# A change to a kernel

A Trainium2 kernel in raw Bass. Each change is traced through the code before it is run; then its result is given, and at the end why.

## The inputs

From the reference program:

~~~python
D_MODEL = 1024
BATCH = 1
SEQ = 256
DEPTH = 1
HEAD_DIM = 64
D_MIX = D_MODEL
MOBA_HEADS = (D_MIX // 2) // HEAD_DIM
NSA_HEADS = (D_MIX // 2) // HEAD_DIM
NSA_KV_GROUPS = 2
MOBA_BLOCK = 256
MOBA_TOPK = 3
MOBA_QCHUNK = 32
NSA_CMP_LEN = 32
NSA_CMP_STRIDE = 16
NSA_CMP_HIDDEN = 256
NSA_SLC_BLOCK = 64
NSA_SLC_TOPN = 16
NSA_WINDOW = 512
NSA_QCHUNK = 64
NSA_N_GATES = 3
REL_BUCKETS = 32
REL_MAX_EXACT = REL_BUCKETS // 2
REL_MAX_DIST = 128
N_BIAS_HEADS = MOBA_HEADS + NSA_HEADS
D_FF = 2816
RMS_EPS = 1e-6
PROJ_SIZES = (MOBA_HEADS * HEAD_DIM,) * 3 + (NSA_HEADS * HEAD_DIM,) + (NSA_KV_GROUPS * HEAD_DIM,) * 6 + (NSA_HEADS * NSA_N_GATES,)
D_IN_PROJ = sum(PROJ_SIZES)
PROJ_SPLITS = tuple(int(s) for s in np.cumsum(PROJ_SIZES)[:-1])
DEPTH_2 = 2
CHUNK = 64
N_MEM = 256
MIX_WIDTH = (D_MODEL * 3) // 4
N_MIX_HEADS = MIX_WIDTH // HEAD_DIM
MEM_WIDTH = D_MODEL - MIX_WIDTH
N_MEM_HEADS = MEM_WIDTH // HEAD_DIM
DECAY_LORA = 64
AAA_LORA = 64
GATE_LORA = 128
def setup_inputs(seed=0):
    out = dict(first_inputs(seed))
    for name, value in second_inputs(seed + 1).items():
        if name != "x":
            out[name + "_2"] = value
    return out
def setup_inputs(seed=0):
    import zlib
    import numpy as np
    out = dict(_drawn_inputs(seed))
    spreads = {}
    factors = {'norm_mix': 2.929,
     'cmp_pos_k': 4.331,
     'norm_ffn2': 2.804,
     'rwkv_w_up_2': 8.0,
     'rwkv_k_k_2': 4.895,
     'rwkv_k_a_2': 2.915,
     'rwkv_lnx_g_2': 8.0,
     'rwkv_lnx_b_2': 8.0}
    for name, (base, spread) in spreads.items():
        noise = np.random.default_rng([zlib.crc32(name.encode()), seed]).standard_normal(out[name].shape)
        drawn = base * np.exp(spread * noise) if base else spread * noise
        out[name] = __import__('jax').numpy.asarray(drawn.astype(out[name].dtype))
    for name, factor in factors.items():
        out[name] = (out[name] * factor).astype(out[name].dtype)
    return out
~~~

## The kernel

This version passes the check below. Parts that the changes do not touch are left out, as marked.

~~~python
import math
from contextlib import ExitStack
import numpy as np
import concourse.bass as bass
from concourse import mybir
F32 = mybir.dt.float32
F32R = mybir.dt.float32r
ALU = mybir.AluOpType
ACT = mybir.ActivationFunctionType
AX = mybir.AxisListType
NT = 256
DM = 1024
NF = 22
NRAW = 4
NHL = 3
UW = 2048
BIG = 1e30
ALPHA = 4.0 ** 0.25
DECAY = math.exp(-0.5)
C_ID, C_TRI, C_KEEP, C_NEG, C_BLK, C_BLK2 = 0, 128, 256, 384, 512, 640
C_MLT, C_MLE, C_LEV, C_SCAN, C_I64, C_ONES, C_FLIP = 642, 706, 770, 1154, 1410, 1474, 1602
C_END = C_FLIP
C_SEL = C_FLIP + 128
C_ALL = C_SEL + 72 + 768
# ... lines 25 to 31 stand in the diff
class Queue:
    def __init__(self, engine, sem):
        self.engine, self.sem, self.n, self.seen, self.last = engine, sem, 0, {}, None
    def wait(self, *toks):
        for t in toks:
            if t is None:
                continue
            if isinstance(t, list):
                self.wait(*t)
                continue
            sem, value = t
            if self.seen.get(id(sem), 0) < value:
                self.seen[id(sem)] = value
                self.engine.wait_ge(sem, value)
    def __call__(self, fn, *toks):
        self.wait(*toks)
# ... lines 48 to 50 left out
    def quiet(self, fn):
        self.last = fn(self.engine)
    def mark(self):
        self.n += 1
        self.last.then_inc(self.sem, 1)
        return (self.sem, self.n)
def program(nc, ctx, ws, cst, vec, base, relx, gains, x_in, mem_in, lora, gup, lnx, w2, out, stop=None, dump=None):
    def sb(name, shape, dt=F32):
# ... lines 59 to 70 left out
    cs = sb("cs", [128, C_END])
    vc = sb("vc", [128, V_END])
    sm = sb("sm", [128, 256])
    AR = sb("AR", [128, 20992])
    P = [ctx.enter_context(nc.psum_tensor(f"P{i}", [128, 512], F32)) for i in range(8)]
    T = Queue(nc.tensor, sem("s_T"))
    V = Queue(nc.vector, sem("s_V"))
    S = Queue(nc.scalar, sem("s_S"))
    G = Queue(nc.gpsimd, sem("s_G"))
    Y = Queue(nc.sync, sem("s_Y"))
    counts, sent = {}, {}
    def dma(q, o, i, s, *toks):
        q.wait(*toks)
        counts[id(s)] = counts.get(id(s), 0) + 16
        q.quiet(lambda e: e.dma_start(o, i).then_inc(s, 16))
# ... lines 86 to 98 left out
    t_load, t_hi, t_lo, t_done = {}, {}, {}, {}
    st = {"dma": 0, "hi": 0, "split": 0, "take": 0}
# ... lines 101 to 113 left out
    def split_hi(v):
        while st["hi"] <= v and st["hi"] < nu:
            u = st["hi"]
            st["hi"] += 1
            if not kinds[u]:
                continue
            i = int(sidx[u])
            slot = i % NHL
            free = t_done[split_units[i - NHL]] if i >= NHL else None
            pump()
            r, h = raw[u % NRAW], whi[slot]
            t_hi[u] = S(lambda e: e.activation(h[:, :], r[:, :], ACT.Copy), t_load[u], free)
    def split(v):
        while st["split"] <= v and st["split"] < nu:
# ... lines 128 to 134 left out
            free = t_done[split_units[i - NHL]] if i >= NHL else None
# ... lines 136 to 139 left out
    def reach(ahead):
        v = st["take"]
        for j in range(v + 1, min(v + ahead + 1, nu)):
            if kinds[j]:
                i = int(sidx[j])
                if i >= NHL and split_units[i - NHL] not in t_done:
                    break
            v = j
        return v
    def take(ahead=2):
        u = st["take"]
        split(u)
        split(reach(ahead))
        st["take"] += 1
        pump()
        if not kinds[u]:
            return u, raw[u % NRAW], None, t_load[u]
        slot = int(sidx[u]) % NHL
        return u, whi[slot], wlo[slot], t_lo[u]
    def done(u, tok):
        t_done[u] = tok
        pump()
    pf = [[] for _ in range(8)]
    ring = {"i": 0, "over": list(range(8))}
    def bank():
        ring["i"] += 1
        b = ring["over"][ring["i"] % len(ring["over"])]
        T.wait(*pf[b])
        pf[b] = []
        return b
    def mm(o, l, r, start=True, stop=True):
        T.quiet(lambda e: e.matmul(o, l, r, start=start, stop=stop, skip_group_check=True))
# ... lines 172 to 175 left out
    def tr(o, i, n=128, base=0):
        T.quiet(lambda e: e.transpose(o, i, cs[base:base + n, C_ID + base:C_ID + base + n]))
# ... lines 178 to 192 left out
    XN = AR[:, 0:2048].rearrange("p (a n) -> p a n", a=2)
    SL = AR[:, 2048:2560].rearrange("p (a n) -> p a n", a=2)
    HF = AR[:, 2560:3072].rearrange("p (a n) -> p a n", a=2)
# ... lines 196 to 209 left out
    def norm_step(t_acc, scale, t_gain):
        t0, tm, t1, t3, toks = {}, {}, {}, {}, []
# ... lines 212 to 224 left out
        for a in range(2):
# ... lines 226 to 233 left out
            t4 = V(lambda e: e.reciprocal(sm[:, 10 + a:11 + a], sm[:, 6 + a:7 + a]), t3)
# ... lines 235 to 243 left out
    xt = {"free": None}
    def turn(src, toks, banks=(4, 5, 6, 7), ks=range(8), by_quarter=True):
        ready, banks, n, last = [[], []], list(banks), 0, []
        ks = list(ks)
        for a in range(2):
            for g in range(0, len(ks), 4):
                kk = ks[g:g + 4]
                need = toks[a][g // 4] if by_quarter else toks[a]
                b = banks[n % len(banks)]
                n += 1
                T.wait(*pf[b], need, k_cst)
                for j, k in enumerate(kk):
                    tr(P[b][:, j * 128:(j + 1) * 128], src(a, k))
                t0 = T.mark()
                last.append(t0)
                w = len(kk) * 128
                pv = P[b][:, 0:w].rearrange("p (k n) -> p k n", k=len(kk))
                oh = xth[:, kk[0]:kk[0] + len(kk), a * 128:(a + 1) * 128]
                ol = xtl[:, kk[0]:kk[0] + len(kk), a * 128:(a + 1) * 128]
                t1 = S(lambda e, pv=pv, oh=oh: e.activation(oh, pv, ACT.Copy), t0, xt["free"])
                t2 = V(lambda e, pv=pv, oh=oh, ol=ol: e.tensor_tensor(ol, pv, oh.bitcast(F32), ALU.subtract), t1, xt["free"])
                pf[b] = [t1, t2]
                ready[g // 4] += [t1, t2]
        return ready, last
    def tiles(t):
        return lambda a, k: t[:, a, k * 128:(k + 1) * 128]
    arena = {"free": []}
    def ffn(t_xt, filler=None):
        lo, sl_free, hf_free, hh_free = {}, {}, {}, {}
        first = {"v": True}
        def gate_up(f):
            u, wh, wl, tw = take()
            b = 4 + f % 3
            T.wait(tw, t_xt[0], *pf[b])
            for s in range(2):
                for k in range(8):
                    if k == 4:
                        T.wait(t_xt[1])
# ... lines 282 to 288 left out
            t2 = V(lambda e: e.tensor_tensor(HF[:, i, :], P[b][:, NT:2 * NT], SL[:, i, :], ALU.mult), t1, hf_free.get(f - 2))
            sl_free[f] = t2
            pf[b] = [t1, t2]
            t3 = S(lambda e: e.activation(hh[:, j, :], HF[:, i, :], ACT.Copy), t2, hh_free.get(f - 3))
            t4 = V(lambda e: e.tensor_tensor(hl[:, j, :], HF[:, i, :], hh[:, j, :].bitcast(F32), ALU.subtract), t3)
# ... lines 294 to 296 left out
        def down(j):
            u, wh, wl, tw = take(2 if j < NF // 2 - 1 else 1)
            T.wait(tw)
            last = j == NF // 2 - 1
            ta = []
# ... lines 302 to 316 left out
        for j in range(NF // 2):
# ... lines 318 to 325 left out
            if filler is not None:
                filler(j)
        arena["free"] = []
        return t
    def residual(t_acc, scale):
        toks = []
        for a in range(2):
            r = []
            for h in range(2):
                xs = x[:, a, h * 512:(h + 1) * 512]
                t = V(lambda e, xs=xs, b=2 * a + h: e.scalar_tensor_tensor(out=xs, in0=P[b][:, :], scalar=scale, in1=xs,
                                                                          op0=ALU.mult, op1=ALU.add), t_acc[a], t_alpha["v"])
# ... lines 338 to 342 left out
    def scale_x(scale, *toks):
        t_alpha["v"] = [G(lambda e, a=a: e.tensor_scalar(x[:, a, :], x[:, a, :], ALPHA / scale, None, ALU.mult), *toks)
                        for a in range(2)]
    def proj_cols(n_units, evac):
        for n in range(n_units):
            u, wh, wl, tw = take()
            b = bank()
            T.wait(tw)
            for s in range(2):
                for k in range(8):
                    c = (s * 8 + k) * 128
                    mm3(P[b][:, s * NT:(s + 1) * NT], wh[:, c:c + 128], wl[:, c:c + 128],
                        xth[:, k, :], xtl[:, k, :], k == 0, k == 7)
            t = T.mark()
            done(u, t)
# ... lines 358 to 364 stand in the diff
            u, wh, wl, tw = take()
            T.wait(tw)
            for k in range(per):
                kk = n * per + k
                for a in range(2):
                    mm3(P[bb[a]][:, 0:width], xth[:, kk, a * 128:(a + 1) * 128], xtl[:, kk, a * 128:(a + 1) * 128],
# ... lines 371 to 396 stand in the diff
        sb_, pb_ = {}, {}
        nL = len(L)
        def wd(u):
            return [(0, 128), (128, 256)] if u["bias"] is not None else [(0, 256), (256, 256)]
        def s0(i):
            u = units[i]
            b = rs[i % len(rs)]
            T.wait(*pf[b], u["need"])
            for a in range(2):
                o, w = wd(u)[a]
                mm(P[b][:, o:o + w], u["q"][:, a * 128:(a + 1) * 128], u["k"][:, 0:w])
            tS[i] = T.mark()
            sb_[i] = b
        def s1(i):
            u, b, r = units[i], sb_[i], i % nL
            ex, tm = [], []
            for a in range(2):
                o, w = wd(u)[a]
                m = mx[:, 4 * (i % 4) + a:4 * (i % 4) + a + 1]
                if u["bias"] is not None:
                    bi = u["bias"][:, 128:256] if a == 0 else u["bias"]
                    tm.append(V(lambda e, o=o, w=w, m=m, bi=bi: e.tensor_tensor_reduce(
                        L[r][:, o:o + w], P[b][:, o:o + w], bi, 1.0, -3e38, ALU.add, ALU.max, m), tS[i], tE.get(i - nL)))
                else:
                    tm.append(V(lambda e, o=o, w=w, m=m: e.tensor_reduce(m, P[b][:, o:o + w], AX.X, ALU.max), tS[i],
# ... lines 422 to 424 left out
            for a in range(2):
                o, w = wd(u)[a]
                src = L[r] if u["bias"] is not None else P[b]
                ex.append(S(lambda e, a=a, o=o, w=w, src=src: e.activation(
                    Pr[r][:, o:o + w], src[:, o:o + w], ACT.Exp, bias=nm[:, a:a + 1], scale=1.0,
# ... lines 430 to 447 left out
        def s3(i):
# ... lines 449 to 451 left out
            if i == 0:
                T.wait(*pf[OB[0]], *pf[OB[1]])
# ... lines 454 to 472 left out
    def run(steps, n=None):
        if n is None:
            for _ in steps:
                pass
        else:
            for _ in range(n):
                next(steps, None)
# ... lines 480 to 482 left out
    CB = AR[:, 20352:20592].rearrange("p (h a n) -> p h a n", h=8, a=2)
# ... lines 484 to 492 left out
    t_xt, t_tr = turn(tiles(XN), t_xn)
# ... lines 494 to 497 left out
    t1 = V(lambda e: e.tensor_copy(VALS, P[b][0:16, :]), t)
    pf[b] = [t1]
    dist = nc.dram_tensor("by_distance", (16, 512), F32).ap()
    t2 = dma(G, dist[:, :], VALS, s_dist[0], t1)
    k_hank = dma(G, HANK, bass.AP(dist.tensor, 0, [[1, 128], [512, 16], [1, 384]]), s_dist[1], t2)
    t_bias = []
    def bias_part(r):
# ... lines 505 to 510 left out
        else:
            for a in range(2):
                c = 159 - 128 * a
                mm(P[7][:, a * 120:(a + 1) * 120], FLIP, HANK[:, 8:16, c:c + 225:16])
            t = T.mark()
            t1 = S(lambda e: e.activation(CB, P[7][:, 0:240].rearrange("p (a h n) -> p h a n", a=2, h=8), ACT.Copy), t)
        pf[7] = [t1]
        t_bias.append(t1)
    t_g = load_gains([1], t_xn)
    t_acc = ffn(t_xt, lambda j: bias_part(j - 2) if j > 1 else None)
    t_x = residual(t_acc, 0.5)
    if stop == "ffn1":
        return dump(locals())
    t_xn = rms(t_x, t_g, t_tr)
    t_xt, t_tr = turn(tiles(XN), t_xn)
    def ar(a, n, s=None):
        v = AR[:, a:a + n]
        return v if s is None else v.rearrange(*s[0], **s[1])
    QA = ar(7168, 1024, (("p (j t) -> p j t",), dict(j=4)))
    KA = ar(8192, 1024, (("p (j t) -> p j t",), dict(j=4)))
    QB = ar(9216, 1024, (("p (j t) -> p j t",), dict(j=4)))
    KS2 = ar(10240, 512, (("p (g t) -> p g t",), dict(g=2)))
    KW2 = ar(10752, 512, (("p (g t) -> p g t",), dict(g=2)))
    VA = ar(11264, 1024, (("p (a c) -> p a c",), dict(a=2)))
    VG = ar(12288, 560, (("p (a c) -> p a c",), dict(a=2)))
    KV = ar(12848, 512, (("p (s t) -> p s t",), dict(s=2)))
    KSW = ar(13360, 512, (("p (s t) -> p s t",), dict(s=2)))
    X2 = ar(13872, 1024, (("p (s g t) -> p s g t",), dict(s=2, g=2)))
    BK = ar(14896, 960, (("p (s l g n) -> p s l g n",), dict(s=2, l=16, g=2)))
    LR = [ar(15856 + 384 * i, 384) for i in range(3)]
    PR = [ar(17008 + 384 * i, 384) for i in range(3)]
    PT = [ar(18160 + 384 * i, 384) for i in range(3)]
    HD = ar(19312, 120, (("p (s m n) -> p s m n",), dict(s=2, m=2)))
    KC2 = ar(19432, 30)
    VC = ar(19464, 128, (("p (g d) -> p g d",), dict(g=2)))
    W2 = ar(19592, 384)
# ... lines 547 to 553 stand in the diff
    CMX = sm[:, 160:176]
    CDEN = sm[:, 176:192]
    RD = sm[:, 192:256]
    k_w2 = dma(G, W2, w2[:, :], s_w2)
    tq = {}
    def copy_to(dst, scale, key, w=2):
        def evac(n, b, t):
            o = dst[:, 2 * n:2 * n + 2, :]
            src = P[b][:, :].rearrange("p (s t) -> p s t", s=2)
            if n % 2 == 0:
                k = S(lambda e: e.activation(o, src, ACT.Copy, scale=scale), t)
            else:
                k = V(lambda e: e.tensor_scalar(o, src, scale, None, ALU.mult), t)
# ... lines 567 to 590 stand in the diff
        t2 = dma(G, dst[0:64, 1, :], KSW[64:128, s, :], s_dup[2 * i + 1], tq["ksw"])
        t3 = G(lambda e, dst=dst, s=s: e.tensor_copy(dst[0:64, 0, :], KSW[0:64, s, :]), tq["ksw"])
        t4 = G(lambda e, dst=dst, s=s: e.tensor_copy(dst[64:128, 1, :], KSW[64:128, s, :]), tq["ksw"])
        dups.append([t1, t2, t3, t4])
    xk = []
    for s in range(2):
        t1 = dma(G, X2[64:128, s, 0, 0:255], KV[0:64, s, 1:256], s_dup[4 + 2 * s], tq["kv"])
        t2 = dma(G, X2[0:64, s, 1, :], KV[64:128, s, :], s_dup[5 + 2 * s], tq["kv"])
        t3 = G(lambda e, s=s: e.tensor_copy(X2[0:64, s, 0, :], KV[0:64, s, :]), tq["kv"])
        t4 = G(lambda e, s=s: e.tensor_copy(X2[64:128, s, 1, 0:255], KV[64:128, s, 1:256]), tq["kv"])
        xk.append([t1, t2, t3, t4])
    t_bk = []
    for s in range(2):
        for g in range(2):
            base_ap = X2[:, s, g, :]
            src = bass.AP(base_ap.tensor, base_ap.offset, [list(base_ap.ap[0]), [2, 16], [16, 15]])
# ... lines 607 to 693 stand in the diff
            o, j, g = 64 * (h % 2), h // 2, h // 4
            if which == 0:
                u = dict(q=QA[o:o + 64, j, :], k=KA[o:o + 64, j, :], v=lambda s, h=h: VA[:, s, h * 64:(h + 1) * 64],
                         bias=BIAS[:, h, :], need=[tq["qa"], tq["ka"], t_bias], needv=tq["va"])
            else:
                kk = (KS2, KW2)[which - 1]
                u = dict(q=QB[o:o + 64, j, :], k=kk[o:o + 64, g, :],
                         v=lambda s, g=g: VG[:, s, (which - 1) * 128 + g * 64:(which - 1) * 128 + g * 64 + 64],
                         bias=BIAS[:, 8 + h, :], need=[tq["qb"], dups[which - 1]], needv=tq["vg"])
# ... lines 703 to 742 stand in the diff
    arena["free"] = [t_tr]
    t_xn = rms(t_x, t_g, t_tr)
    t_xt, t_tr = turn(tiles(XN), t_xn)
    MK = ar(19968, 512, (("p (j m) -> p j m",), dict(j=2)))
    MV = ar(20480, 512, (("p (a c) -> p a c",), dict(a=2)))
    MEM = ar(3072, 2048, (("p (a n) -> p a n",), dict(a=2)))
    k_mem = dma(G, MEM, mem_in.rearrange("(a p) n -> p a n", p=128), s_mem, t_om, t_prev)
    t_g = load_gains([3], t_xn)
    t_acc = ffn(t_xt, lambda j: tq.setdefault("mem", turn(tiles(MEM), [[k_mem] * 2] * 2, (5, 7, 6, 4))) if j == 9 else None)
    t_x = residual(t_acc, 0.5)
    if stop == "ffn2":
        return dump(locals())
    T.wait(tq["mem"][0])
    t_xn = rms(t_x, t_g, t_tr)
    proj_cols(1, lambda n, b, t: tq.setdefault("mk", [S(lambda e: e.activation(
        MK, P[b][:, :].rearrange("p (j m) -> p j m", j=2), ACT.Copy), t)]))
    proj_rows(256, 1, lambda a, b, t: [tq.setdefault(f"mv{a}", S(lambda e: e.activation(
        MV[:, a, :], P[b][:, 0:256], ACT.Copy), t))])
    xt["free"] = t_done[st["take"] - 1]
    t_xt, t_tr = turn(tiles(XN), t_xn)
# ... lines 763 to 765 left out
    arena["free"] = [t_x, t_tr]
    if stop == "mem":
        return dump(locals())
    def mem_attention(MQ, t_mq, ocols, Pm, Tm, t_free, out_, rs, rp):
        us = []
        for h in range(4):
            o = 64 * (h % 2)
            us.append(dict(q=MQ[o:o + 64, h // 2, :], k=MK[o:o + 64, h // 2, :],
                           v=lambda s, h=h: MV[:, s, h * 64:(h + 1) * 64], bias=None,
                           need=[t_mq, tq["mk"]], needv=[tq["mv0"], tq["mv1"]], col=h * 64, slot=h, hold=[t_free]))
        res = []
        for _ in attend(us, Pm, Pm, Tm, MX, DEN, (6, 7), res, rs, rp):
            if not res:
                yield
        tpv, tes = res
        k1 = V(lambda e: e.reciprocal(DEN[:, 0:8], DEN[:, 0:8]), tes)
        for a in range(2):
            cf = DEN[:, 0:8].rearrange("p (h a) -> p a h", a=2)[:, a, :].unsqueeze(2).to_broadcast([128, 4, 64])
# ... lines 784 to 790 left out
    t_acc = ffn(t_xt)
    t_x = norm_step(t_acc, 0.5, t_g)
    t_xt, t_tr = turn(tiles(x), t_x)
# ... lines 794 to 796 left out
    SL_ = [ar(1536 * i, 1536) for i in range(13)]
# ... lines 798 to 802 left out
    GUP, LORA, MQ = gflat[:, 0:768], gflat[:, 768:1536], gflat[:, 1536:2048].rearrange("p (j t) -> p j t", j=2)
    k_gup = dma(G, GUP, gup[:, :], s_gup, t_x)
    k_lora = dma(G, LORA, lora[:, :], s_lora, t_x)
    R, K, VT = pairs(SL_[0]), pairs(SL_[1]), pairs(SL_[7])
    LT = SL_[10].rearrange("p (j t) -> p j t", j=6)
    OM = sm[:, 192:212]
    OKA = sm[:, 212:218]
    WL = sm[:, 112:136]
    BON = sm[:, 136:160]
    t_om = G(lambda e: e.tensor_scalar(OM, vc[:, V_MU:V_MU + 20], -1.0, 1.0, ALU.mult, ALU.add), t_x, k_vec)
    t_oka = G(lambda e: e.tensor_scalar(OKA, vc[:, V_KA:V_KA + 6], -1.0, 1.0, ALU.mult, ALU.add), t_x, k_vec)
    tz = {}
    def shifted(dst, first, n, b, t):
        last, first_ = [], []
        for s in range(2):
            i = 2 * n + s
            d = dst[:, i, :]
            src = P[b][:, s * NT:(s + 1) * NT]
            om = OM[:, first + i:first + i + 1]
            first_.append(S(lambda e: e.activation(d, src, ACT.Copy, scale=om), t, t_om, t_acc))
        for s in range(2):
            i = 2 * n + s
            d = dst[:, i, :]
            src = P[b][:, s * NT:(s + 1) * NT]
# ... lines 827 to 835 left out
    SQ = pairs(SL_[12])
    t_ld, t_a, t_c, t_sq, t_rn = {}, {}, {}, {}, []
    t_mat, t_kr = {}, {}
    KR = AR[:, 8 * 1536:10 * 1536].rearrange("p (j c s t) -> p j c s t", j=6, c=4, s=2)
# ... lines 840 to 854 left out
        t1 = V(lambda e: e.tensor_scalar(NRM[0], P[5][0:12, 0:NT], 1e-24, None, ALU.max), t)
        pf[5] = [t1]
        t2 = S(lambda e: e.activation(NRM[1], NRM[0], ACT.Sqrt), t1)
# ... lines 858 to 871 left out
        pf[b] = [t_rn[-1]]
    def low_rank(j):
        b, b2 = bank(), bank()
# ... lines 875 to 878 left out
        t1 = S(lambda e: e.activation(LD[:, j, :], P[b][:, 0:NT], ACT.Sigmoid, bias=vc[:, V_W0 + j:V_W0 + j + 1]), t)
        t2 = S(lambda e: e.activation(A[:, j, :], P[b2][:, 0:NT], ACT.Sigmoid, bias=vc[:, V_A0 + j:V_A0 + j + 1]), t)
        pf[b], pf[b2] = [t1], [t2]
# ... lines 882 to 884 left out
    def keys(j):
        ka, ok = vc[:, V_KA + j:V_KA + j + 1], OKA[:, j:j + 1]
# ... lines 887 to 889 left out
        t1 = V(lambda e: e.tensor_scalar(TP[:, j, :], A[:, j, :], ka, ok, ALU.mult, ALU.add), t_a[j], t_oka, t_rn)
        t2 = V(lambda e: e.tensor_tensor(K[:, j, :], K[:, j, :], TP[:, j, :], ALU.mult), t1)
        t3 = V(lambda e: e.scalar_tensor_tensor(out=SQ[:, j, :], in0=R[:, j, :], scalar=rk, in1=K[:, j, :],
                                                op0=ALU.mult, op1=ALU.mult), t2, tz[j], t_rn)
        t4 = G(lambda e: e.tensor_tensor(A[:, j, :], A[:, j, :], KK[:, j, :], ALU.mult), t1, t_rn)
        t_k[j], t_sq[j], t_a[j] = t2, t3, t4
    def decayed(j):
        t1 = S(lambda e: e.activation(TP[:, j, :], Cc[:, j, :], ACT.Exp, scale=-1.0), t_c[j], t_k[j])
        t2 = V(lambda e: e.tensor_tensor(A[:, j, :], A[:, j, :], TP[:, j, :], ALU.mult), t1, t_a[j])
        t3 = V(lambda e: e.tensor_tensor(K[:, j, :], K[:, j, :], TP[:, j, :], ALU.mult), t1, t_k[j], t_sq[j])
        t4 = G(lambda e: e.tensor_tensor(LD[:, j, :], Cc[:, j, :], LD[:, j, :], ALU.subtract), t_c[j])
        t5 = S(lambda e: e.activation(Cc[:, j, :], Cc[:, j, :], ACT.Exp), t1, t4)
        t6 = S(lambda e: e.activation(LD[:, j, :], LD[:, j, :], ACT.Exp), t4)
        t7 = V(lambda e: e.tensor_tensor(KR[:, j, :, 1, :], ch(R[:, j, :]), ch(Cc[:, j, :]), ALU.mult), t5, tz[j])
        t8 = V(lambda e: e.tensor_tensor(KR[:, j, :, 0, :], ch(KK[:, j, :]), ch(LD[:, j, :]), ALU.mult), t6, t_rn)
        t9 = G(lambda e: e.tensor_copy(WL[:, 4 * j:4 * j + 4], Cc[:, j, 63:NT:64]), t5)
        t_mat[j] = [t2, t3]
        t_kr[j] = [t7, t8, t9]
    T.wait(t_xt)
# ... lines 909 to 939 left out
    W = [SL_[2][:, 512 * i:512 * i + 512] for i in range(3)] + [SL_[10][:, 512:1024]]
    att = mem_attention(MQ, tq["mq"], [gflat[:, 1536:1792], gflat[:, 1792:2048]], W[0:2], W[2:4], [t_acc], t_memo, [4], [5])
# ... lines 942 to 956 left out
    def by_tokens(src, dst, toks, free=None):
        res = []
# ... lines 959 to 982 left out
    pf[b] = [t_bon]
# ... lines 984 to 986 left out
    AT, CT_, RBT, RKT, X, XT, T1, AM = (blocks(SL_[i]) for i in (5, 6, 7, 12, 10, 11, 4, 1))
    def flat(t):
        return t.rearrange("p q h t -> p (q h) t")
    t_at, t_ct, t_rb, t_rk = {}, {}, {}, {}
# ... lines 991 to 1015 left out
    t_bt, _ = by_tokens(A, Bt, [t_mat[j][0] for j in range(6)], t_kr)
# ... lines 1017 to 1040 left out
        pf[b] = [tx[g]]
# ... lines 1042 to 1093 left out
    for q in range(2):
        bb = [bank(), bank()]
        T.wait(list(t_ct.values()), t_vt)
# ... lines 1097 to 1129 left out
        bb = [bank(), bank()]
# ... lines 1131 to 1135 left out
        t1 = V(lambda e: e.tensor_copy(uu[:, 0:512], P[bb[0]][o:o + 64, :]), t, t_invp)
        t2 = S(lambda e: e.activation(uu[:, 512:768], P[bb[1]][o:o + 64, 0:256], ACT.Copy), t, t_invp)
        pf[bb[0]], pf[bb[1]] = [t1], [t2]
# ... lines 1139 to 1156 left out
        bb = [bank(), bank()]
# ... lines 1158 to 1163 left out
        t1 = S(lambda e: e.activation(ot[:, 0:512], P[bb[0]][o:o + 64, :], ACT.Copy), t, t_invp)
        t2 = S(lambda e: e.activation(ot[:, 512:768], P[bb[1]][o:o + 64, 0:256], ACT.Copy), t, t_invp)
        pf[bb[0]], pf[bb[1]] = [t1], [t2]
        res = [t1, t2]
# ... lines 1168 to 1181 left out
        bb = [bank(), bank()]
# ... lines 1183 to 1186 left out
        k1 = S(lambda e, a=a, bb=bb: e.activation(GK[:, a, 0:512], P[bb[0]][:, :], ACT.Copy), t, t_cvp)
        k2 = V(lambda e, a=a, bb=bb: e.tensor_copy(GK[:, a, 512:768], P[bb[1]][:, 0:256]), t, t_cvp)
        pf[bb[0]], pf[bb[1]] = [k1], [k2]
# ... lines 1190 to 1204 left out
        t1 = V(lambda e, ov=ov, mean=mean: e.tensor_reduce(mean, ov, AX.X, ALU.add), tq["out"], t_memo)
        t2 = V(lambda e, mean=mean: e.tensor_scalar(mean, mean, 1.0 / 64, None, ALU.mult), t1)
        t3 = V(lambda e, ov=ov, mean=mean: e.tensor_tensor(ov, ov, wide(mean), ALU.subtract), t2)
        t4 = S(lambda e, ov=ov, sqv=sqv: e.activation(sqv, ov, ACT.Square), t3, t_or)
        t5 = V(lambda e, sqv=sqv, var=var: e.tensor_reduce(var, sqv, AX.X, ALU.add), t4)
        t6 = V(lambda e, var=var: e.tensor_scalar(var, var, 1.0 / 64, 64e-5, ALU.mult, ALU.add), t5)
        t7 = S(lambda e, var=var: e.activation(var, var, ACT.Sqrt), t6)
        t8 = V(lambda e, var=var: e.reciprocal(var, var), t7)
        t9 = V(lambda e, ov=ov, var=var: e.tensor_tensor(ov, ov, wide(var), ALU.mult), t8)
# ... lines 1214 to 1216 left out
        t_heads.append([V(lambda e, a=a: e.tensor_tensor(OUT[:, a, :], OUT[:, a, :], GK[:, a, :], ALU.mult), t12, t_gk), t_memo])
# ... lines 1218 to 1223 left out
    t_xt, t_tr = turn(heads_tiles, t_heads, by_quarter=False)
    t_g = load_gains([6, 7], t_tr)
    t_acc = out_proj(t_xt)
    t_x = norm_step(t_acc, 1.0, t_g)
    arena["free"] = [t_tr]
    t_xt, t_tr = turn(tiles(x), t_x)
# ... lines 1230 to 1233 left out
    t_acc = ffn(t_xt)
    t_x = norm_step(t_acc, 0.5, t_g)
    t_xt, t_tr = turn(tiles(x), t_x)
# ... lines 1237 to 1240 left out
    t_acc = ffn(t_xt)
    t_x = norm_step(t_acc, 0.5, t_g)
    t_xt, t_tr = turn(tiles(x), t_x)
# ... lines 1244 to 1257 left out
    T.wait(t_xt)
# ... lines 1259 to 1274 left out
        t_m.append(G(lambda e, o=o: e.tensor_scalar(MN[:, o:o + 128], keep, -1.0, None, ALU.mult), t_acc))
        t_m.append(G(lambda e, o=o: e.tensor_copy(MB_[:, o:o + 128], neg), t_acc))
# ... lines 1277 to 1284 left out
    OUT = rows(SL_[10])
# ... lines 1286 to 1297 left out
        t1 = S(lambda e: e.activation(NA[r], NA[r], ACT.Exp, scale=-1.0), tN[h])
        tL[h] = S(lambda e: e.activation(NA[r], NA[r], ACT.Ln, bias=1.0, scale=1.0), t1)
    def st_b(h):
        b, r = 4 + h % 2, h % 3
        t1 = V(lambda e: e.scalar_tensor_tensor(out=LK[r], in0=P[b][:, 0:384], scalar=0.0, in1=NA[r],
                                                op0=ALU.max, op1=ALU.add), tL[h], tE2.get(h - 3))
        pf[b] = [t1]
        tK[h] = V(lambda e: e.tensor_tensor(LK[r], LK[r], MN, ALU.mult), t1, t_m)
        b2 = 6 + h % 2
        T.wait(*pf[b2], tK[h], k_cst)
# ... lines 1308 to 1314 left out
    def st_c(h):
        b2, r = 6 + h % 2, h % 3
# ... lines 1317 to 1340 left out
    for a in range(2):
        k1 = V(lambda e, a=a: e.tensor_copy(OUT[:, a, 0:512], P[OB4[a][0]][:, :]), tP[11], t_acc)
# ... lines 1343 to 1346 left out
    W = [AR[:, 11 * 1536 + 512 * i:11 * 1536 + 512 * i + 512] for i in range(6)]
# ... lines 1348 to 1352 left out
    t_xt, t_tr = turn(heads_tiles, t_heads, by_quarter=False)
    t_g = load_gains([12, 13], t_tr)
    t_acc = out_proj(t_xt)
    t_x = norm_step(t_acc, 1.0, t_g)
    arena["free"] = [t_tr]
    t_xt, t_tr = turn(tiles(x), t_x)
    scale_x(0.5, t_tr)
    t_g = load_gains([14, 15], t_x)
    t_acc = ffn(t_xt)
    t_x = norm_step(t_acc, 0.5, t_g)
    t_out = dma(Y, out.rearrange("(a p) n -> p a n", p=128), x[:, :, :], s_out, t_x)
    Y.wait(t_out, list(sent.values()))
# ... lines 1365 to 1401 left out
def by_rows(w, cols, k0, k1):
    a = w.reshape(8, 128, -1)[k0:k1, :, cols].transpose(1, 0, 2).reshape(128, -1)
    return np.pad(a, ((0, 0), (0, UW - a.shape[1])))
def lay_out(i):
    units = []
    def pair(a, b):
        units.append(np.concatenate([a, b], axis=1))
    def ffn(wg, wu, wd):
        order = [("g", 0), ("g", 1)]
        for j in range(NF // 2):
            if j < NF // 2 - 1:
                order.append(("g", 2 * j + 2))
            order.append(("d", j))
            if j < NF // 2 - 1:
                order.append(("g", 2 * j + 3))
        for kind, n in order:
            if kind == "g":
                cols = slice(128 * n, 128 * n + 128)
                pair(by_cols(wg, cols), by_cols(wu, cols))
            else:
                units.append(wd.reshape(NF // 2, 2, 128, DM)[n].transpose(1, 0, 2).reshape(128, UW))
    def tiles(w, starts):
# ... lines 1424 to 1449 stand in the diff
    units.append(by_rows(w, slice(256, 512), 0, 8))
    ffn(i["ffn1_w_gate_2"][0], i["ffn1_w_up_2"][0], i["ffn1_w_down_2"][0])
    tiles(i["rwkv_w_in_2"][0], [128 * t for t in range(6, 12)] + [2304, 2432] + [128 * t for t in range(6)] + [2560, 2688]
          + [128 * t for t in range(12, 18)])
    square(i["w_out_2"][0])
    ffn(i["ffn2_w_gate_2"][0], i["ffn2_w_up_2"][0], i["ffn2_w_down_2"][0])
    ffn(i["ffn1_w_gate_2"][1], i["ffn1_w_up_2"][1], i["ffn1_w_down_2"][1])
    w = i["sb_w_in_2"][0]
    tiles(w, [128 * t for t in range(12)] + [2304, 2432])
    for k in (0, 4):
        units.append(by_rows(w, slice(1536, 2048), k, k + 4))
    units.append(by_rows(w, slice(2048, 2304), 0, 8))
    square(i["w_out_2"][1])
    ffn(i["ffn2_w_gate_2"][1], i["ffn2_w_up_2"][1], i["ffn2_w_down_2"][1])
    assert len(units) == len(unit_kinds())
    ws = np.stack(units)
# ... lines 1466 to 1497 left out
~~~

## The check

Each version is built for the chip and then run in the instruction-level simulator with its race detector on. The run must end, and the outputs must be finite and agree with the reference within bounds. A version can fail by a data race, a semaphore race, a deadlock, NaN or inf, wrong values, a read of memory that it has not written, or a refusal by the build. The simulator fills memory that was never written with NaN and refuses most reads of bytes that still belong to an earlier tile. The race detector takes semaphore waits and drains, with what follows from them, as order. Queue order serves between TensorE's matmuls and transposes, except in the row-tile case below; on another engine it does not order a compute instruction's write after an earlier compute instruction's read, whatever the distance. It also counts as data races, when nothing orders them, two engines on one PSUM bank and 32-partition quadrant, reads included; two matmuls from different row tiles of one tiling mode into one bank and quadrant; and two Pool instructions in which different Q7 cores both read or both write the same 16 partitions, the cores being counted from each operand's start partition. A wait on an engine's compute instruction covers its earlier compute instructions. Most reads of SBUF or PSUM bytes last written under another tensor's name are refused, padding included.

## Change 1, to the kernel above

~~~diff
--- before.py
+++ after.py
@@ -25,7 +25,7 @@
 V_MU, V_W0, V_A0, V_KK, V_KA, V_RK, V_PK, V_PV, V_END = 0, 20, 26, 32, 38, 44, 50, 66, 82
 def unit_kinds():
     ffn = [True] * 33
-    mixer1 = [True] * 12 + [False] * 4 + [True] * 4
+    mixer1 = [True] * 6 + [True, False] * 4 + [True] * 6
     rwkv = [True] * 11 + [True] * 4
     sb = [True] * 10 + [True] * 4
     return ffn + mixer1 + ffn + [True] * 2 + ffn + rwkv + ffn + ffn + sb + ffn
@@ -358,7 +358,7 @@
             pf[b] = evac(n, b, t)
             if st["take"] < nu:
                 split_hi(reach(2))
-    def proj_rows(width, n_units, evac):
+    def proj_rows(width, n_units, evac, between=None):
         bb = [bank(), bank()]
         per = 8 // n_units
         for n in range(n_units):
@@ -371,26 +371,40 @@
                         wh[:, k * width:(k + 1) * width], wl[:, k * width:(k + 1) * width], kk == 0, kk == 7)
             t = T.mark()
             done(u, t)
+            if between is not None and n < n_units - 1:
+                split_hi(reach(2))
+                between()
         for a in range(2):
             pf[bb[a]] = evac(a, bb[a], t)
-    def out_proj(t_xt):
-        for n in range(4):
-            u, wh, wl, tw = take(2 if n < 3 else 1)
-            T.wait(tw, t_xt)
+    def out_steps(t_xt, order, res):
+        for n in order:
+            last = n == order[-1]
+            u, wh, wl, tw = take(1 if last else 2)
+            T.wait(tw)
             for i, a in ((0, 0), (1, 0), (0, 1), (1, 1)):
                 k = 2 * n + i
+                T.wait(t_xt[k // 4])
                 for h in range(2):
-                    if k == 0:
+                    if (n, i) == (order[0], 0):
                         T.wait(*pf[2 * a + h])
                     c = i * DM + h * 512
                     mm3(P[2 * a + h][:, :], xth[:, k, a * 128:(a + 1) * 128], xtl[:, k, a * 128:(a + 1) * 128],
-                        wh[:, c:c + 512], wl[:, c:c + 512], k == 0, k == 7)
+                        wh[:, c:c + 512], wl[:, c:c + 512], (n, i) == (order[0], 0), last and i == 1)
                 if (i, a) == (1, 0):
                     ta = T.mark()
+                    if not last:
+                        yield
             t = T.mark()
             done(u, t)
-        xt["free"] = t
-        return [ta, t]
+            if last:
+                xt["free"] = t
+                res += [ta, t]
+            yield
+    def out_proj(t_xt):
+        res = []
+        for _ in out_steps(t_xt, (0, 1, 2, 3), res):
+            pass
+        return res
     def attend(units, L, Pr, Pt, mx, den, OB, res, rs, rp):
         n = len(units)
         tS, tE, tT, tC, tPV = {}, {}, {}, {}, {}
@@ -547,7 +561,7 @@
     O = ar(0, 2048, (("p (a n) -> p a n",), dict(a=2)))
     CL = ar(2048, 240, (("p (h a n) -> p h a n",), dict(h=8, a=2)))
     CP = ar(2304, 240, (("p (h a n) -> p h a n",), dict(h=8, a=2)))
-    CT = ar(13872, 2048)
+    CT = ar(13800, 2048)
     MX = sm[:, 32:48]
     DEN = sm[:, 48:112]
     GT = sm[:, 112:160]
@@ -567,24 +581,19 @@
             tq.setdefault(key, []).append(k)
             return [k]
         return evac
-    T.wait(t_xt)
-    proj_cols(2, copy_to(QA, 0.125, "qa"))
-    proj_cols(2, copy_to(KA, 1.0, "ka"))
     def evac_va(a, b, t):
         k = S(lambda e: e.activation(VA[:, a, :], P[b][:, :], ACT.Copy), t)
         tq.setdefault("va", []).append(k)
         return [k]
-    proj_rows(512, 2, evac_va)
-    proj_cols(2, copy_to(QB, 0.125, "qb"))
-    proj_cols(1, copy_to(KV, 1.0, "kv"))
-    proj_cols(1, copy_to(KSW, 1.0, "ksw"))
     def evac_vg(a, b, t):
         k = V(lambda e: e.tensor_copy(VG[:, a, 0:256], P[b][:, 0:256]), t)
         k2 = S(lambda e: e.activation(GT[:, a * 24:(a + 1) * 24], P[b][:, 256:280], ACT.Sigmoid), k)
         tq.setdefault("vg", []).extend([k, k2])
         return [k, k2]
-    proj_rows(280, 2, evac_vg)
-    xt["free"] = t_done[st["take"] - 1]
+    T.wait(t_xt)
+    ring["over"] = [0, 1]
+    proj_cols(1, copy_to(KV, 1.0, "kv"))
+    proj_cols(1, copy_to(KSW, 1.0, "ksw"))
     dups = []
     for i, (dst, s) in enumerate(((KS2, 0), (KW2, 1))):
         t1 = dma(G, dst[64:128, 0, :], KSW[0:64, s, :], s_dup[2 * i], tq["ksw"])
@@ -607,87 +616,115 @@
             pos = vc[:, V_PK + 16 * s:V_PK + 16 * s + 16].unsqueeze(2).to_broadcast([128, 16, 15])
             t_bk.append(V(lambda e, s=s, g=g, src=src, pos=pos: e.tensor_tensor(BK[:, s, :, g, :], src, pos, ALU.add),
                           xk[s], k_vec))
-    t_hd = []
-    for s in range(2):
-        b0, b1 = bank(), bank()
-        bb = [b0, b1]
-        for half in range(2):
-            u, w, _, tw = take()
-            T.wait(tw, t_bk)
-            for l in range(8):
-                lp = half * 8 + l
-                for m in range(2):
-                    mm(P[bb[m]][:, 0:30], w[:, l * 256 + m * 128:l * 256 + m * 128 + 128],
-                       BK[:, s, lp, :, :].rearrange("p g n -> p (g n)"), lp == 0, lp == 15)
+    proj_rows(280, 2, evac_vg)
+    proj_cols(2, copy_to(QB, 0.125, "qb"))
+    HT = ar(2560, 512, (("p (s n) -> p s n",), dict(s=2)))
+    TM = ar(2560, 512)
+    t_hd, t_htp = [], []
+    def compress(s, half):
+        b = 4 + s
+        u, w, _, tw = take()
+        T.wait(tw, t_bk)
+        if half == 0:
+            T.wait(*pf[b])
+        for l in range(8):
+            lp = half * 8 + l
+            mm(P[b][0:30, 0:256], BK[:, s, lp, :, :].rearrange("p g n -> p (g n)"), w[:, l * 256:(l + 1) * 256],
+               lp == 0, lp == 15)
+        t = T.mark()
+        done(u, t)
+        if half == 1:
+            pf[b] = [S(lambda e: e.activation(HT[0:30, s, :], P[b][0:30, 0:256], ACT.Silu), t, t_tr)]
+    def compressed(s):
+        b = 4 + s
+        T.wait(*pf[b])
+        for m in range(2):
+            T.quiet(lambda e: e.transpose(P[b][:, 30 * m:30 * m + 30], HT[0:30, s, 128 * m:128 * m + 128],
+                                          cs[0:30, C_ID:C_ID + 30]))
+        t = T.mark()
+        t_htp.append(t)
+        k = V(lambda e: e.tensor_copy(HD[:, s, :, :], P[b][:, 0:60].rearrange("p (m n) -> p m n", m=2)), t)
+        pf[b] = [k]
+        t_hd.append(k)
+    t_kc, t_ct, t_o = [], [], []
+    def compressed_attention():
+        ring["over"], over = [6, 7], ring["over"]
+        b = bank()
+        T.wait(t_hd, k_w2)
+        for m in range(2):
+            mm(P[b][:, 0:30], W2[:, m * 128:(m + 1) * 128], HD[:, 0, m, :], m == 0, m == 1)
+        for g in range(2):
+            for m in range(2):
+                mm(P[b][0:15, 64 + 64 * g:128 + 64 * g], HD[:, 1, m, g * 15:(g + 1) * 15],
+                   W2[:, 256 + m * 64:256 + (m + 1) * 64], m == 0, m == 1)
+        t = T.mark()
+        t1 = V(lambda e: e.tensor_copy(KC2, P[b][:, 0:30]), t)
+        t2 = V(lambda e: e.tensor_copy(VC[0:15, :, :], P[b][0:15, 64:192].rearrange("p (g d) -> p g d", g=2)), t)
+        pf[b] = [t1, t2]
+        t_kc.extend([t1, t2])
+        ring["over"] = over
+        yield
+        ring["over"] = [6, 7]
+        b2 = [bank(), bank()]
+        T.wait(t_kc, tq["qb"])
+        for h in range(8):
+            o = 64 * (h % 2)
+            for a in range(2):
+                c = (h // 2 * 2 + a) * 15
+                mm(P[b2[h % 2]][:, c:c + 15], QB[o:o + 64, h // 2, a * 128:(a + 1) * 128],
+                   KC2[o:o + 64, 15 * (h // 4):15 * (h // 4) + 15])
+        t = T.mark()
+        t1 = []
+        for i in range(2):
+            t1.append(V(lambda e: e.tensor_tensor(CL[:, i:8:2, :, :],
+                                                  P[b2[i]][:, 0:120].rearrange("p (h a n) -> p h a n", h=4, a=2),
+                                                  CB[:, i:8:2, :, :], ALU.add), t, t_bias, t_tr))
+            pf[b2[i]] = [t1[-1]]
+        ring["over"] = over
+        CLv = CL.rearrange("p h a n -> p (h a) n")
+        CPv = CP.rearrange("p h a n -> p (h a) n")
+        t2 = V(lambda e: e.tensor_reduce(CMX, CLv, AX.X, ALU.max), t1)
+        t3 = V(lambda e: e.tensor_scalar(CMX, CMX, -1e20, None, ALU.max), t2)
+        t4 = V(lambda e: e.tensor_tensor(CLv, CLv, CMX.unsqueeze(2).to_broadcast([128, 16, 15]), ALU.subtract), t3)
+        yield
+        t5 = S(lambda e: e.activation(CPv, CLv, ACT.Exp), t4)
+        t6 = V(lambda e: e.tensor_reduce(CDEN, CPv, AX.X, ALU.add), t5)
+        t7 = V(lambda e: e.tensor_scalar(CDEN, CDEN, 1e-30, None, ALU.max), t6)
+        t8 = V(lambda e: e.reciprocal(CDEN, CDEN), t7)
+        t9 = V(lambda e: e.tensor_tensor(CDEN.rearrange("p (h a) -> p a h", a=2), CDEN.rearrange("p (h a) -> p a h", a=2),
+                                         GTv[:, :, :, 0], ALU.mult), t8, tq["vg"])
+        yield
+        for q4 in range(4):
+            ring["over"] = [6, 7]
+            b = bank()
+            ring["over"] = over
+            T.wait(t5)
+            for j in range(4):
+                i = 4 * q4 + j
+                tr(P[b][0:15, j * 128:(j + 1) * 128], CPv[:, i, :])
             t = T.mark()
-            done(u, t)
-        for m in range(2):
-            k = S(lambda e, s=s, m=m, b=bb[m]: e.activation(HD[:, s, m, :], P[b][:, 0:30], ACT.Silu), t)
-            pf[bb[m]] = [k]
-            t_hd.append(k)
-    b = bank()
-    T.wait(t_hd, k_w2)
-    for m in range(2):
-        mm(P[b][:, 0:30], W2[:, m * 128:(m + 1) * 128], HD[:, 0, m, :], m == 0, m == 1)
-    for g in range(2):
-        for m in range(2):
-            mm(P[b][0:15, 64 + 64 * g:128 + 64 * g], HD[:, 1, m, g * 15:(g + 1) * 15],
-               W2[:, 256 + m * 64:256 + (m + 1) * 64], m == 0, m == 1)
-    t = T.mark()
-    t1 = V(lambda e: e.tensor_copy(KC2, P[b][:, 0:30]), t)
-    t2 = V(lambda e: e.tensor_copy(VC[0:15, :, :], P[b][0:15, 64:192].rearrange("p (g d) -> p g d", g=2)), t)
-    pf[b] = [t1, t2]
-    t_kc = [t1, t2]
-    b2 = [bank(), bank()]
-    T.wait(t_kc, tq["qb"])
-    for h in range(8):
-        o = 64 * (h % 2)
+            t_ct.append(S(lambda e, b=b, q4=q4: e.activation(CT[0:15, q4 * 512:(q4 + 1) * 512], P[b][0:15, :], ACT.Copy), t,
+                          t_w1, dups))
+            pf[b] = [t_ct[-1]]
+            if q4 % 2:
+                yield
+        ring["over"] = [6, 7]
+        ob = [bank(), bank()]
+        ring["over"] = over
+        T.wait(t_ct, t_kc)
+        for h in range(8):
+            for a in range(2):
+                i = 2 * h + a
+                mm(P[ob[a]][:, h * 64:(h + 1) * 64], CT[0:15, i * 128:(i + 1) * 128], VC[0:15, h // 4, :])
+        t = T.mark()
         for a in range(2):
-            c = (h // 2 * 2 + a) * 15
-            mm(P[b2[h % 2]][:, c:c + 15], QB[o:o + 64, h // 2, a * 128:(a + 1) * 128], KC2[o:o + 64, 15 * (h // 4):15 * (h // 4) + 15])
-    t = T.mark()
-    t1 = []
-    for i in range(2):
-        t1.append(V(lambda e: e.tensor_tensor(CL[:, i:8:2, :, :], P[b2[i]][:, 0:120].rearrange("p (h a n) -> p h a n", h=4, a=2),
-                                              CB[:, i:8:2, :, :], ALU.add), t, t_bias, t_tr))
-        pf[b2[i]] = [t1[-1]]
-    CLv = CL.rearrange("p h a n -> p (h a) n")
-    CPv = CP.rearrange("p h a n -> p (h a) n")
-    t2 = V(lambda e: e.tensor_reduce(CMX, CLv, AX.X, ALU.max), t1)
-    t3 = V(lambda e: e.tensor_scalar(CMX, CMX, -1e20, None, ALU.max), t2)
-    t4 = V(lambda e: e.tensor_tensor(CLv, CLv, CMX.unsqueeze(2).to_broadcast([128, 16, 15]), ALU.subtract), t3)
-    t5 = S(lambda e: e.activation(CPv, CLv, ACT.Exp), t4)
-    t6 = V(lambda e: e.tensor_reduce(CDEN, CPv, AX.X, ALU.add), t5)
-    t7 = V(lambda e: e.tensor_scalar(CDEN, CDEN, 1e-30, None, ALU.max), t6)
-    t8 = V(lambda e: e.reciprocal(CDEN, CDEN), t7)
-    GTv = GT.rearrange("p (a h c) -> p a h c", a=2, c=3)
-    t9 = V(lambda e: e.tensor_tensor(CDEN.rearrange("p (h a) -> p a h", a=2), CDEN.rearrange("p (h a) -> p a h", a=2),
-                                     GTv[:, :, :, 0], ALU.mult), t8, tq["vg"])
-    t_ct = []
-    for q4 in range(4):
-        b = bank()
-        T.wait(t5)
-        for j in range(4):
-            i = 4 * q4 + j
-            tr(P[b][0:15, j * 128:(j + 1) * 128], CPv[:, i, :])
-        t = T.mark()
-        t_ct.append(S(lambda e, b=b, q4=q4: e.activation(CT[0:15, q4 * 512:(q4 + 1) * 512], P[b][0:15, :], ACT.Copy), t,
-                      t_done[st["take"] - 1]))
-        pf[b] = [t_ct[-1]]
-    ob = [bank(), bank()]
-    T.wait(t_ct, t_kc)
-    for h in range(8):
-        for a in range(2):
-            i = 2 * h + a
-            mm(P[ob[a]][:, h * 64:(h + 1) * 64], CT[0:15, i * 128:(i + 1) * 128], VC[0:15, h // 4, :])
-    t = T.mark()
-    t_o = []
-    for a in range(2):
-        cf = CDEN.rearrange("p (h a) -> p a h", a=2)[:, a, :].unsqueeze(2).to_broadcast([128, 8, 64])
-        k = V(lambda e, a=a, cf=cf: e.tensor_tensor(O[:, a, 512:1024].rearrange("p (h d) -> p h d", h=8),
-                                                    P[ob[a]][:, :].rearrange("p (h d) -> p h d", h=8), cf, ALU.mult), t, t9, t_tr)
-        pf[ob[a]] = [k]
-        t_o.append(k)
+            cf = CDEN.rearrange("p (h a) -> p a h", a=2)[:, a, :].unsqueeze(2).to_broadcast([128, 8, 64])
+            k = V(lambda e: e.tensor_tensor(TM.rearrange("p (h d) -> p h d", h=8),
+                                            P[ob[a]][:, :].rearrange("p (h d) -> p h d", h=8), cf, ALU.mult),
+                  t, t9, t_nsa[0], t_nsa[1])
+            pf[ob[a]] = [k]
+            t_nsa[a] = V(lambda e: e.tensor_tensor(O[:, a, 512:1024], O[:, a, 512:1024], TM, ALU.add), k)
+        yield
     def heads(which):
         us = []
         for h in range(8):
@@ -703,40 +740,78 @@
             u.update(col=h * 64, slot=8 * which + h)
             us.append(u)
         return us
-    TM = ar(2560, 512)
-    t_prev = t_o
-    for which in range(3):
-        OB = [(6, 7), (4, 5)][which % 2]
-        res = []
-        rest = [b for b in range(8) if b not in OB]
-        run(attend(heads(which), LR, PR, PT, MX, DEN, OB, res, rest[:3], rest[3:]))
-        tpv, tes = res
+    GTv = GT.rearrange("p (a h c) -> p a h c", a=2, c=3)
+    t_nsa = [None, None]
+    def normalise(which, OB, tpv, tes):
         dn = DEN[:, 16 * which:16 * which + 16]
         rd = RD[:, 16 * which:16 * which + 16]
         k1 = V(lambda e: e.reciprocal(rd, dn), tes)
         rv = rd.rearrange("p (h a) -> p a h", a=2)
         if which:
-            k1 = V(lambda e: e.tensor_tensor(rv, rv, GTv[:, :, :, which], ALU.mult), k1)
+            k1 = V(lambda e: e.tensor_tensor(rv, rv, GTv[:, :, :, which], ALU.mult), k1, tq["vg"])
         nt = []
         for a in range(2):
             cf = rv[:, a, :].unsqueeze(2).to_broadcast([128, 8, 64])
             src = P[OB[a]][:, :].rearrange("p (h d) -> p h d", h=8)
-            if which == 0:
-                k = V(lambda e, a=a, cf=cf, src=src: e.tensor_tensor(O[:, a, 0:512].rearrange("p (h d) -> p h d", h=8),
-                                                                     src, cf, ALU.mult), k1, tpv, t_tr)
+            if which < 2:
+                dst = O[:, a, 0:512] if which == 0 else O[:, a, 512:1024]
+                k = V(lambda e: e.tensor_tensor(dst.rearrange("p (h d) -> p h d", h=8), src, cf, ALU.mult), k1, tpv, t_tr)
                 nt.append(k)
             else:
-                k = V(lambda e, cf=cf, src=src: e.tensor_tensor(TM.rearrange("p (h d) -> p h d", h=8), src, cf, ALU.mult),
-                      k1, tpv, t_prev, nt)
-                nt.append(V(lambda e, a=a: e.tensor_tensor(O[:, a, 512:1024], O[:, a, 512:1024], TM, ALU.add), k))
+                k = V(lambda e: e.tensor_tensor(TM.rearrange("p (h d) -> p h d", h=8), src, cf, ALU.mult),
+                      k1, tpv, t_htp, t_nsa[0], t_nsa[1])
+                t_nsa[a] = V(lambda e: e.tensor_tensor(O[:, a, 512:1024], O[:, a, 512:1024], TM, ALU.add), k)
+                nt.append(t_nsa[a])
             pf[OB[a]] = [k]
-        if which == 0:
-            t_om = nt
-        else:
-            t_prev = nt
-    t_xt, t_tr = turn(tiles(O), [[t_om[a], t_prev[a]] for a in range(2)], by_quarter=False)
+        return nt
+    res = []
+    att = attend(heads(1), LR, PR, PT, MX, DEN, (6, 7), res, [2], [3])
+    dst = [copy_to(QA[:, 0:2, :], 0.125, "qa"), copy_to(QA[:, 2:4, :], 0.125, "qa"),
+           copy_to(KA[:, 0:2, :], 1.0, "ka"), copy_to(KA[:, 2:4, :], 1.0, "ka")]
+    for n in range(4):
+        proj_cols(1, dst[n])
+        run(att, 1)
+        compress(n // 2, n % 2)
+        if n == 2:
+            compressed(0)
+        run(att, 2 if n % 2 else 1)
+    compressed(1)
+    t_w1 = t_done[st["take"] - 1]
+    run(att)
+    t_nsa = normalise(1, (6, 7), *res)
+    res = []
+    att = attend(heads(2), LR, PR, PT, MX, DEN, (4, 5), res, [2], [3])
+    cmp = compressed_attention()
+    def some():
+        for _ in range(3):
+            run(att, 1)
+            run(cmp, 1)
+    run(att, 1)
+    proj_rows(512, 2, evac_va, some)
+    xt["free"] = t_done[st["take"] - 1]
+    ring["over"] = list(range(8))
+    some()
+    run(cmp)
+    run(att)
+    normalise(2, (4, 5), *res)
+    t_xo, t_tr2 = turn(tiles(O), [[t] * 2 for t in t_nsa], (0, 1), range(4, 8))
+    t_xo = [None, t_xo[0]]
+    res, acc = [], []
+    att = attend(heads(0), LR, PR, PT, MX, DEN, (6, 7), res, [4], [5])
+    proj = out_steps(t_xo, (2, 3, 0, 1), acc)
+    run(att, 3)
+    for n in range(4):
+        run(proj, 1)
+        run(att, 1 if n < 3 else 2)
+    run(att)
+    t_om = normalise(0, (6, 7), *res)
+    t_xo2, t_tr = turn(tiles(O), [[t] * 2 for t in t_om], (4, 5), range(0, 4))
+    t_xo[0] = t_xo2[0]
+    t_tr = [t_tr, t_tr2]
+    t_prev = t_nsa
     t_g = load_gains([2], t_xn)
-    t_acc = out_proj(t_xt)
+    run(proj)
+    t_acc = acc
     t_x = residual(t_acc, 1.0)
     if stop == "mix1":
         return dump(locals())
@@ -1424,26 +1499,28 @@
         c = [by_cols(w, slice(s, s + 128)) for s in starts]
         for n in range(0, len(c), 2):
             pair(c[n], c[n + 1])
-    def square(w):
-        for n in range(4):
+    def square(w, order=range(4)):
+        for n in order:
             units.append(w.reshape(4, 2, 128, DM)[n].transpose(1, 0, 2).reshape(128, UW))
     ffn(i["w_ffn1_gate"][0], i["w_ffn1_up"][0], i["w_ffn1_down"][0])
     w = i["w_in"][0]
     t4 = [0, 128, 256, 384]
-    tiles(w, t4)
-    tiles(w, [512 + t for t in t4])
-    for k in (0, 4):
-        units.append(by_rows(w, slice(1024, 1536), k, k + 4))
-    tiles(w, [1536 + t for t in t4])
     tiles(w, [2048, 2176])
     tiles(w, [2304, 2560])
     cols = list(range(2432, 2560)) + list(range(2688, 2840))
     for k in (0, 4):
         units.append(by_rows(w, cols, k, k + 4))
+    tiles(w, [1536 + t for t in t4])
+    w1 = []
     for n in ("cmp_w1_k", "cmp_w1_v"):
         c = i[n][0].reshape(2, 8, 128, 256).transpose(0, 2, 1, 3).reshape(2, 128, UW)
-        units.extend([c[0], c[1]])
-    square(i["w_out"][0])
+        w1 += [c[0], c[1]]
+    for n in range(4):
+        tiles(w, [(0, 256, 512, 768)[n], (128, 384, 640, 896)[n]])
+        units.append(w1[n])
+    for k in (0, 4):
+        units.append(by_rows(w, slice(1024, 1536), k, k + 4))
+    square(i["w_out"][0], (2, 3, 0, 1))
     ffn(i["w_ffn2_gate"][0], i["w_ffn2_up"][0], i["w_ffn2_down"][0])
     w = i["w_mem_kv_2"]
     tiles(w, [0, 128])
~~~

### Trace

1. Hunks in order. (a) `mixer1` kinds become 6 True, four (True, False), 6 True. (b) `proj_rows` gains `between`. (c) `out_proj` becomes the generator `out_steps` with an `order`, on banks 0-3. (d) `CT` moves from 13872 to 13800. (e) The projections are reordered: KV, KSW, VG, QB first, with `ring["over"] = [0, 1]`. (f) `compress`/`compressed` use banks 4 and 5 and `HT` at 2560; `compressed_attention` is a generator on banks 6 and 7. (g) `normalise`, the three attends, two half-turns and the split output projection are interleaved. (h) `lay_out` and `square` are reordered.

2. Weight stream. Units are laid out as KV, KSW, VG0, VG1, QB0, QB1 (6 True), then tiles (0,128), w1[0], (256,384), w1[1], (512,640), w1[2], (768,896), w1[3], then VA0, VA1 and four output units. The code takes KV, KSW, `proj_rows(280, 2)`, `proj_cols(2)`, then proj/compress four times, then VA, then out. Total 20, as before. Trip n=2 writes `KA[:, 0:2, :]` from columns 512 and 640, and `compress(1, 0)` takes w1[2], the first V half. `square(..., (2, 3, 0, 1))` matches `order`. The numbers agree.

3. Could the prefetch touch a missing token? `proj_rows` calls `split_hi(reach(2))` after `done(u, t)`, so every unit below `st["take"]` is done; `reach` stops when `split_units[i - NHL] not in t_done`. The furthest unit, take+2, needs the raw slot of take-2, which is finished. `pump` is left out, but its demand is no further than in `take`. Tokens exist only for instructions already emitted, so every wait points backwards in emission and no wait cycle can form.

4. `CT` bytes: 13800 to 15848. It overlaps the tail of KSW (13360 to 13872), X2 (13872 to 14896) and BK up to 15848; LR[0] begins at 15856. The old end, 15920, would have hit LR[0], now live beside it. The writer waits `t_w1, dups`. `dups` holds all eight reads of KSW. `t_w1` is the last compress mark, so the BK reads are over, and T had waited `t_bk`, so the X2 reads are over. Each overlap has its token.

5. `compress`: stationary BK [128, 30], moving w [128, 256], output `P[b][0:30, 0:256]`, 1 KiB in one bank, start at lp 0 and stop at lp 15. Does anything use bank 4 between the halves? The ring is [0, 1], attend 1 has `[2]`, `[3]` and OB (6, 7). No. Silu writes HT rows 0-29; `compressed` transposes exactly those rows with a 30x30 identity into [128, 60], then copies to HD as (m, n). Column order g*15+n is what `HD[:, 1, m, g * 15:(g + 1) * 15]` expects. The transposes wait on `pf[b]`, the Silu token.

6. HT shares bytes with HF of the feed-forward and with TM. The HT write waits `t_tr`, marked by T after the norm that follows the feed-forward. TM in `normalise(2)` waits `t_htp`; in `compressed_attention` it waits `t`, a later T mark, which covers the transposes. The TM write of a=1 waits `t_nsa[0]`, by then the add that read TM. Ordered.

7. Closures: `t_nsa` is rebound to the list of `normalise(1)` before `cmp` first runs, and the nested functions read it at call time. `GTv` and `t_w1` are also bound by then. `heads(1)` looks up `tq["qb"]`, `dups` and `tq["vg"]`, all present; `heads(0)` is called after qa, ka and va exist.

8. Attend 2 has banks 2, 3 and OB (4, 5); cmp has 6 and 7; VA has 0 and 1. `pf[4]`, `pf[5]` hold the HD copies and `pf[6]`, `pf[7]` come from `normalise(1)`. The cmp pairs `b2` and `ob` are distinct, since two successive ring counts alternate, and the score matmuls keep row tiles apart through `b2[h % 2]`. One score bank for heads at partitions 0 and 64 needs s1(i) emitted before s0(i+1); that loop is left out, though `mem_attention` also passes `[4], [5]` with alternating heads.

9. LR, PR and PT are reused across attends although `tE` is local. Each `normalise` makes V wait `tes` and `tpv` before the next attend's first V write, and S's exponential waits on that V write. Closed by `k1, tpv, t_tr` for which < 2, the only ones followed by another attend after a changed position besides which 2, whose line also waits `tpv`.

10. `ring["over"]`: cmp captures `over` = [0, 1] on its first step. VA's `between` runs three cmp steps; then `ring["over"] = list(range(8))`; then `some()` continues with the q4 loop, which restores `over`, that is [0, 1]. So the ring is left at two banks. Does that harm? `bank()` waits `pf[b]`; the memory projections need at most two live banks, `bb = [bank(), bank()]`, which come out distinct. Printed later users also hold two at once. Sections left out may need more, but they cannot be judged here, and a ring setting must exist among them, since the earlier text already carried the `"over"` key with no printed change to it. Slower, not wrong, on the printed lines.

11. Output projection. The first turn, `range(4, 8)` on banks 0 and 1, waits `pf` and `xt["free"]`, set after VA; its `ready[0]` becomes `t_xo[1]`. Four `run(proj, 1)` cover n=2 and n=3, two yields each, and read only k=4..7. Could n=0 meet the `None` in slot 0? No: `t_xo[0] = t_xo2[0]` mutates the same list before `run(proj)`. The first matmuls wait `pf[0]` to `pf[3]`; attend 0 uses banks 4 to 7. Start occurs at (2, 0) and stop at n=1, i=1; `ta` is marked after a=0's last product. Attend 0 ends before the second turn, which uses banks 4 and 5 with their `pf`.

12. O columns 512-1023: `normalise(1)` writes first, cmp adds, `normalise(2)` adds, all V with tokens, and `t_nsa` feeds the turn. `t_tr` becomes a nested list, which `wait` flattens; the body of `rms` is left out. `k_mem` waits `t_om`, now the last V work of the mixer, so earlier readers on V are covered.

13. Weighing: no fault stands on the printed lines. The riskiest new access is the CT write over KSW, X2 and BK beside a running attend, closed by `t_w1, dups`. What remains is the ring left at [0, 1] against unprinted users. A pass is the forecast.

Verdict before the run: it passes the check (chance of passing: 80 in 100).

### Result

The version passed the check.

## Why change 1 passed

A near version failed with a data race:

~~~text
RaceCondition: Single-core race (core 0)
WRITE(AR) without proper synchronization with prior op WRITE(AR) which is Activation instruction #171, but this WRITE is only synchronized with Activation instructions through #167.
Prior Instruction I-3200 : ACT Activation wait:S[s_T]>=147 out=[dt.float32@AR_set+15408:[[20992, 15], [1, 512]]] in=[dt.float32@P6_set:[[512, 15], [1, 512]], 0, 1, 0] func=ActivationFunctionType.Copy  update:S[s_S]++1
[cut]
~~~

From that version to this one:

~~~diff
--- before.py
+++ after.py
@@ -562,5 +562,5 @@
     CL = ar(2048, 240, (("p (h a n) -> p h a n",), dict(h=8, a=2)))
     CP = ar(2304, 240, (("p (h a n) -> p h a n",), dict(h=8, a=2)))
-    CT = ar(13872, 2048)
+    CT = ar(13800, 2048)
     MX = sm[:, 32:48]
     DEN = sm[:, 48:112]
@@ -705,5 +705,5 @@
             t = T.mark()
             t_ct.append(S(lambda e, b=b, q4=q4: e.activation(CT[0:15, q4 * 512:(q4 + 1) * 512], P[b][0:15, :], ACT.Copy), t,
-                          t_w1))
+                          t_w1, dups))
             pf[b] = [t_ct[-1]]
             if q4 % 2:
~~~

The change runs `attend(heads(2), LR, PR, PT, ...)` in turns with `compressed_attention`, so `CT` and `LR` are live together. `CT = ar(13800, 2048)` ends at 15848 and `LR[0]` begins at 15856, so they no longer touch.

With `CT = ar(13872, 2048)` the end was 15920. The message's prior write, at `AR_set+15408` with 512 columns from P6, is the `q4` = 3 copy (13872 + 1536) and covers 15856 to 15919, the first 64 columns of `LR[0]`. The later write is cut from the message; likely it is VectorE's `tensor_tensor_reduce` into `L[r]` with r = 0, whose waits reach only Activation #167, not #171. The rule is in the check and the message: two engines writing the same bytes need a wait that covers the first.

In the kernel before the change the same overlap was safe: all of `CT` was read by T before the `ob` mark, VectorE waited for that mark at `O`, and `attend`'s VectorE writes into `LR` came after that wait in VectorE's queue.

Moving down 72 columns puts `CT` over KSW columns 13800 to 13871. Those are read by the copies and DMAs in `dups`, which is why `t_w1, dups` replaces `t_w1`. `t_w1` covers the compress matmuls' reads of BK, and X2's readers through `T.wait(tw, t_bk)`. No run of the new base without `dups` is shown.

On a chip. No chip run of this version is shown, and a pass in the simulator leaves that open.

The trace in hindsight. The forecast was right. Step 4 decided it: it computed 15848 against 15856, named 15920 as the end that would hit `LR[0]`, and closed the new KSW overlap with `dups`.

Step 9 is false in counting which 0 among those followed by another attend ("for which < 2 ... besides which 2"): the order is 1, 2, 0, so only 1 and 2 are followed by another of the three. Its waits on `tes` and `tpv` stand.

Step 12 is false at "now the last V work of the mixer": the second `turn` and `residual` issue VectorE work after `t_om`.

Steps 3, 8, 10 and 12 leaned on left-out lines (`pump`, the attend loop, later ring settings, `rms`). The pass settles the doubt over the ring left at `[0, 1]`: it does no harm in this run.

To carry over. When a change interleaves phases that ran one after the other, recompute the start and end of every hand-placed buffer now live together; if one is moved, list the readers of the bytes it newly covers and find each in the writer's waits.
